# A change to a kernel

A Trainium2 kernel in Tile. Each change is traced through the code before it is run; then its result is given, and at the end why.

## The inputs

From the reference program:

~~~python
D_MODEL = 2048
BATCH = 1
SEQ = 256
DEPTH = 1
HEAD_DIM = 128
NORM_EPS = 1e-6
SB_HEADS = 8
SB_WIDTH = SB_HEADS * HEAD_DIM
SB_BLOCK = 128
CONV_WIDTH = 1024
CONV_KERNEL = 31
SGU_WIDTH = 1024
SGU_GROUPS = 8
SGU_CHUNK = 128
DIL_PATTERNS = ((128, 1), (512, 4), (2048, 16))
DIL_NGROUPS = 3
DIL_SLOTS = 8
DIL_WIDTH = DIL_SLOTS * HEAD_DIM
DIL_BLOCK = 128
N_BRANCH = 4
BRANCH_WIDTH = 1024
IN_SIZES = (SB_WIDTH, SB_WIDTH, SB_WIDTH, SB_WIDTH,
            CONV_WIDTH, CONV_WIDTH, CONV_WIDTH,
            SGU_WIDTH, SGU_WIDTH, SGU_WIDTH,
            DIL_NGROUPS * DIL_WIDTH, DIL_NGROUPS * DIL_WIDTH,
            DIL_WIDTH, DIL_WIDTH)
IN_WIDTH = 18432
kernel_name = "hybrid_sb_conv_sgu_dilated_block"
_first_inputs = setup_inputs
_narrow_inputs = setup_inputs
~~~

The reference program's inputs, by name, type and shape:

~~~text
x: float32 [1, 256, 2048]
norm_g: float32 [1, 2048]
w_in: float32 [1, 2048, 18432]
conv_w: float32 [1, 31, 1024]
conv_b: float32 [1, 1024]
conv_ln_g: float32 [1, 1024]
conv_ln_b: float32 [1, 1024]
sgu_ln_g: float32 [1, 1024]
sgu_ln_b: float32 [1, 1024]
sgu_w: float32 [1, 8, 128, 128]
sgu_b: float32 [1, 8, 128]
w_branch: float32 [1, 4, 1024, 2048]
w_gate: float32 [1, 2048, 8192]
b_gate: float32 [1, 8192]
w_out: float32 [1, 2048, 2048]
final_g: float32 [2048]
~~~

## The kernel

This version passes the check below.

~~~python
from contextlib import ExitStack
import numpy as np
import concourse.bass as bass
import concourse.tile as tile
from concourse import mybir
from concourse._compat import with_exitstack
F32 = mybir.dt.float32
F32R = mybir.dt.float32r
AF = mybir.ActivationFunctionType
ALU = mybir.AluOpType
AX = mybir.AxisListType
P = 128
S = 256
D = 2048
KD = D // P
BW = 1024
KB = BW // P
NH = 8
TAPS = 31
EPS = 1e-6
SCALE = 128 ** -0.5
NEG = -1.0e30
SPLIT_AHEAD = 300
CONV_BEHIND = 100
OFF = dict(a_q=0, a_k=1024, a_v=2048, a_g=3072, b_a=4096, b_b=5120, b_g=6144,
           c_u=7168, c_v=8192, c_g=9216, d_q=10240, d_k=13312, d_v=16384, d_g=17408)
BRANCH = dict(a=0, b=1, c=2, d=3)
def weight_plan():
    plan = []
    def t(name, i):
        plan.append(("in", OFF[name] // P + i))
    def n(name):
        for c in range(2):
            for q in range(4):
                plan.append(("inN", OFF[name] // 512 + c, q))
    def gate(b):
        for i in range(8):
            plan.append(("gate", BRANCH[b] * 16 + 2 * i))
            plan.append(("gate", BRANCH[b] * 16 + 2 * i + 1))
            plan.append(("br", BRANCH[b], i))
    n("d_v")
    for h in range(0, NH, 2):
        t("d_g", h)
        t("d_g", h + 1)
        for hh in (h, h + 1):
            for g in range(3):
                t("d_q", 8 * g + hh)
                t("d_k", 8 * g + hh)
    for i in range(8):
        t("b_a", i)
        t("b_b", i)
    gate("d")
    n("a_v")
    for h in range(0, NH, 2):
        t("a_g", h)
        t("a_g", h + 1)
        for hh in (h, h + 1):
            t("a_q", hh)
            t("a_k", hh)
    for i in range(8):
        t("b_g", i)
    gate("b")
    n("c_v")
    for i in range(8):
        t("c_u", i)
        t("c_g", i)
    gate("a")
    gate("c")
    for c in range(4):
        for q in range(4):
            plan.append(("out", c, q))
    return plan
C_ID, C_TRI, C_ONE, C_NEGM = 0, 128, 256, 384
C_N = 768
V_NG, V_BG, V_CW, V_CB, V_LG, V_LB = 0, 16, 80, 328, 336, 344
V_N = 352
@with_exitstack
def hybrid_block(ctx: ExitStack, tc, w, x, xT, vec, cst, dmask, sgu_wT, sgu_lg, sgu_lb, sgu_b, final_g, out):
    nc = tc.nc
    V, A, T = nc.vector, nc.scalar, nc.tensor
    cp = ctx.enter_context(tc.tile_pool(name="cst", bufs=1))
    big = ctx.enter_context(tc.tile_pool(name="big", bufs=1))
    y_p = ctx.enter_context(tc.tile_pool(name="y", bufs=2))
    t8_p = ctx.enter_context(tc.tile_pool(name="t8", bufs=3))
    st_p = ctx.enter_context(tc.tile_pool(name="st", bufs=3))
    sp_p = ctx.enter_context(tc.tile_pool(name="sp", bufs=5))
    ev_p = ctx.enter_context(tc.tile_pool(name="ev", bufs=2))
    qk_p = ctx.enter_context(tc.tile_pool(name="qk", bufs=6))
    sc_p = ctx.enter_context(tc.tile_pool(name="sc", bufs=3))
    sm_p = ctx.enter_context(tc.tile_pool(name="sm", bufs=4))
    ps_mm = ctx.enter_context(tc.tile_pool(name="psm", bufs=2, space=bass.MemoryType.PSUM))
    ps_2 = ctx.enter_context(tc.tile_pool(name="ps2", bufs=1, space=bass.MemoryType.PSUM))
    ps_s = ctx.enter_context(tc.tile_pool(name="pss", bufs=2, space=bass.MemoryType.PSUM))
    plan = weight_plan()
    pos = [0]
    def load_weights(expect, pieces=1, between=None):
        i = pos[0]
        assert plan[i] == expect, (plan[i], expect)
        pos[0] += 1
        st = st_p.tile([P, 2048], F32, tag="st", name="st")
        n = 2048 // pieces
        for c in range(pieces):
            nc.sync.dma_start(st[:, c * n:(c + 1) * n], w[i][:, c * n:(c + 1) * n])
            if between is not None:
                between(c)
        return st
    def split(hi, lo, src):
        A.activation(hi, src, AF.Copy)
        V.tensor_sub(lo, src, hi.bitcast(F32))
    def next_weights(expect, his=None, los=None):
        st = load_weights(expect)
        res = []
        for c in range(2):
            hi = his[c] if his else sp_p.tile([P, 1024], F32R, tag="hi", name="hi")[:]
            lo = los[c] if los else sp_p.tile([P, 1024], F32R, tag="lo", name="lo")[:]
            with tc.high_priority(SPLIT_AHEAD):
                split(hi, lo, st[:, c * 1024:(c + 1) * 1024])
            res.append((hi, lo))
        return res
    pending = []
    def later(n, fn):
        pending.append([n, fn])
    def tick():
        due = []
        for e in list(pending):
            e[0] -= 1
            if e[0] <= 0:
                pending.remove(e)
                due.append(e[1])
        for fn in due:
            fn()
    def flush():
        while pending:
            tick()
    vec_sb = cp.tile([P, V_N], F32, name="vec_sb")
    nc.scalar.dma_start(vec_sb[:, 0:V_BG], vec[:, 0:V_BG])
    cst_sb = cp.tile([P, C_N], F32, name="cst_sb")
    warm = sm_p.tile([P, 2], F32, tag="rc", bufs=1, name="warm")
    nc.gpsimd.memset(warm[:], 1.0)
    A.activation(warm[:], warm[:], AF.Copy)
    ident = cst_sb[:, C_ID:C_ID + P]
    tri = cst_sb[:, C_TRI:C_TRI + P]
    ones = cst_sb[:, C_ONE:C_ONE + P]
    negm = cst_sb[:, C_NEGM:C_NEGM + 384]
    def rsqrt(dst, src, n, shape):
        w = shape[1]
        sc = ev_p.tile([P, 2, w], F32, tag="bt" if w == S else f"rs{w}", name="rs")
        vp, sq = sc[:, 0, :], sc[:, 1, :]
        V.tensor_scalar(vp, src, 1.0 / n, EPS, op0=ALU.mult, op1=ALU.add)
        A.activation(sq, vp, AF.Sqrt)
        V.reciprocal(dst, sq)
        if shape[1] == 1:
            V.scalar_tensor_tensor(sq, dst, vp, dst, op0=ALU.mult, op1=ALU.mult)
        else:
            V.tensor_mul(sq, dst, dst)
            V.tensor_mul(sq, sq, vp)
        V.tensor_scalar(sq, sq, -0.5, 1.5, op0=ALU.mult, op1=ALU.add)
        V.tensor_mul(dst, dst, sq)
    xt = big.tile([P, KD, S], F32, tag="m16", name="xt")
    xu = [y_p.tile([P, KD, S], F32R, tag="y", name=f"xu{i}") for i in range(2)]
    xhl = big.tile([P, KD, 2 * S], F32R, tag="xhl", name="xhl")
    rstd = sm_p.tile([P, S], F32, tag="mean", bufs=1, name="rstd")
    rstd_n = cp.tile([P, 2], F32, name="rstd_n")
    def load_x(k, n):
        nc.sync.dma_start(xt[:, k:k + n, :], xT[:, k:k + n, :])
    def norm_g(k):
        return vec_sb[:, V_NG + k:V_NG + k + 1]
    def split_x(k):
        A.activation(xu[0][:, k, :], xt[:, k, :], AF.Copy, scale=norm_g(k))
        V.scalar_tensor_tensor(xu[1][:, k, :], xt[:, k, :], norm_g(k), xu[0][:, k, :].bitcast(F32),
                               op0=ALU.mult, op1=ALU.subtract)
    def make_h():
        nc.sync.dma_start(cst_sb[:], cst)
        red = ev_p.tile([P, 2, S], F32, tag="bt", name="red")
        rd2 = ev_p.tile([P, 2, S], F32, tag="bt", name="rd2")
        for q in range(4):
            if q % 2 == 0:
                xsq = t8_p.tile([P, KB, S], F32, tag="t8", name="xsq")
            part = xsq[:, 4 * (q % 2):4 * (q % 2) + 4, :]
            A.activation(part, xt[:, 4 * q:4 * q + 4, :], AF.Square)
            V.tensor_reduce((red if q < 2 else rd2)[:, q % 2, :], part.rearrange("p k t -> p t k"),
                            axis=AX.X, op=ALU.add)
        V.tensor_add(red[:], red[:], rd2[:])
        pp = ps_2.tile([P, 2, 512], F32, tag="a2", name="pp")
        pst, psn = pp[:, 0, :], pp[:, 1, :]
        T.matmul(pst[:, :S], ones, red[:, 0, :], start=True, stop=False)
        T.matmul(pst[:, :S], ones, red[:, 1, :], start=False, stop=True)
        rsqrt(rstd[:], pst[:, :S], float(D), [P, S])
        for q in range(4):
            for k in range(4 * q, 4 * q + 4):
                V.scalar_tensor_tensor(xt[:, k, :], xt[:, k, :], norm_g(k), rstd[:], op0=ALU.mult, op1=ALU.mult)
            ks = slice(4 * q, 4 * q + 4)
            split(xhl[:, ks, 0:S], xhl[:, ks, S:2 * S], xt[:, ks, :])
        for b in range(2):
            T.matmul(psn[:, b:b + 1], rstd[0:1, b * P:(b + 1) * P], ones[0:1, 0:1], start=True, stop=True)
        V.tensor_copy(rstd_n[:], psn[:, 0:2])
    def mm_t(ps, j, weights, rhs, nk):
        for k in range(nk):
            hi, lo = weights[k // 8]
            o = (k % 8) * P
            def full(start, stop):
                T.matmul(ps[:, j, :], hi[:, o:o + P], rhs[:, k, :], start=start, stop=stop)
            def half():
                T.matmul(ps[:, j, 0:S], lo[:, o:o + P], rhs[:, k, 0:S], start=False, stop=False)
            if k < nk - 1:
                full(k == 0, False)
                half()
            else:
                half()
                full(False, True)
    def unit_t(e0, e1):
        ps = ps_mm.tile([P, 2, 512], F32, tag="mm", name="ps")
        mm_t(ps, 0, next_weights(e0), xhl, KD)
        mm_t(ps, 1, next_weights(e1), xhl, KD)
        tick()
        return ps
    def evac(ps, dst):
        bt = ev_p.tile([P, 2, S], F32, tag="bt", name="bt")
        A.activation(bt[:], ps[:, :, S:2 * S], AF.Copy)
        V.tensor_add(dst, ps[:, :, 0:S], bt[:])
    def ft(name, i):
        return ("in", OFF[name] // P + i)
    def proj_t(e0, e1):
        ps = unit_t(e0, e1)
        dst = qk_p.tile([P, 2, S], F32, tag="qk", name="dst")
        evac(ps, dst[:])
        return dst
    def mm_n(ps, weights, k0, lh, first, last, tbs=(0, 1)):
        for kk in range(4):
            hi, lo = weights[kk // 2]
            o = (kk % 2) * 512
            for tb in tbs:
                st = first and kk == 0
                sp = last and kk == 3
                T.matmul(ps[:, tb, :], lh(k0 + kk, 0, tb), hi[:, o:o + 512], start=st, stop=False)
                T.matmul(ps[:, tb, :], lh(k0 + kk, 0, tb), lo[:, o:o + 512], start=False, stop=False)
                T.matmul(ps[:, tb, :], lh(k0 + kk, 1, tb), hi[:, o:o + 512], start=False, stop=sp)
    def x_lh(k, part, tb):
        return xhl[:, k, part * S + tb * P:part * S + (tb + 1) * P]
    def xu_lh(k, part, tb):
        return xu[part][:, k, tb * P:(tb + 1) * P]
    def first_weights(q, expect):
        if q == 0:
            st = load_weights(expect, 4, lambda c: load_x(2 * c, 2) if c < 2 else None)
        elif q == 1:
            st = load_weights(expect, 2, lambda c: load_x(4 + 4 * c, 4))
        else:
            st = load_weights(expect, 1, lambda c: load_x(12, 4) if q == 2 else None)
        n = 512 if q == 0 else 1024
        res = []
        for c in range(2):
            hi = sp_p.tile([P, 1024], F32R, tag="hi", name="hi")[:]
            lo = sp_p.tile([P, 1024], F32R, tag="lo", name="lo")[:]
            for o in range(0, 1024, n):
                for k in range(n // 512):
                    split_x(4 * q + 2 * c + o // 512 + k)
                split(hi[:, o:o + n], lo[:, o:o + n], st[:, c * 1024 + o:c * 1024 + o + n])
            res.append((hi, lo))
        return res
    def proj_n(name, c, step=None, first=False):
        ps = ps_mm.tile([P, 2, 512], F32, tag="mm", name="psn")
        for q in range(4):
            e = ("inN", OFF[name] // 512 + c, q)
            wts = first_weights(q, e) if first and c == 0 else next_weights(e)
            mm_n(ps, wts, 4 * q, xu_lh if first else x_lh, q == 0, q == 3)
            if q % 2:
                tick()
            if step is not None:
                step()
        if first and c == 0:
            make_h()
        return ps
    def proj_v(name, step=None, first=False):
        v = t8_p.tile([P, 2, BW], F32, tag="t8", name="v")
        for c in range(2):
            ps = proj_n(name, c, step=step, first=first)
            for tb in range(2):
                A.activation(v[:, tb, c * 512:(c + 1) * 512], ps[:, tb, :], AF.Copy,
                             scale=rstd_n[:, tb:tb + 1] if first else 1.0)
        return v
    def new_y():
        return y_p.tile([P, KB, 2 * S], F32R, tag="y", name="y")
    def put_y(y, i, n, src):
        A.activation(y[:, i:i + n, 0:S], src, AF.Copy)
        V.tensor_sub(y[:, i:i + n, S:2 * S], src, y[:, i:i + n, 0:S].bitcast(F32))
    def gate_proj(b, y, first=False, sink=None, step=None):
        bi = BRANCH[b]
        for i in range(8):
            gt = proj_t(("gate", bi * 16 + 2 * i), ("gate", bi * 16 + 2 * i + 1))
            for j in range(2):
                c = V_BG + bi * 16 + 2 * i + j
                A.activation(gt[:, j, :], gt[:, j, :], AF.Sigmoid, bias=vec_sb[:, c:c + 1])
            ps = ps_2.tile([P, 2, 512], F32, tag="a2", name="psy")
            wts = next_weights(("br", bi, i))
            for j in range(2):
                mm_t(ps, j, [wts[j]], y, KB)
            tick()
            m = merged[:, 2 * i:2 * i + 2, :]
            yt = qk_p.tile([P, 2, S], F32, tag="qk", name="yt")
            evac(ps, yt[:])
            if first:
                V.tensor_mul(m, yt[:], gt[:])
            else:
                V.tensor_mul(yt[:], yt[:], gt[:])
                if sink is None:
                    V.tensor_add(m, m, yt[:])
                else:
                    V.tensor_add(yt[:], yt[:], m)
                    sink(i, yt)
            if step is not None:
                step()
    vd = proj_v("d_v", first=True)
    nc.gpsimd.dma_start(vec_sb[:, V_BG:], vec[:, V_BG:])
    dm = big.tile([P, KD, S], F32, tag="m16", name="dm")
    dmv = dm[:].rearrange("p a b -> p (a b)")
    nc.gpsimd.dma_start(dmv[:, 0:1152], dmask)
    yd = new_y()
    def d_head(h, sg):
        e0 = sc_p.tile([P, 3, P], F32, tag="e0", bufs=1, name="e0")
        e1 = sc_p.tile([P, 3, S], F32, tag="e1", bufs=1, name="e1")
        sm = sm_p.tile([P, 16], F32, tag="sm", name="sm")
        def scores(g, qk, qs):
            s = ps_s.tile([P, 512], F32, tag="s", name="s")
            T.matmul(s[:, 0:P], qk[:, 0, 0:P], qk[:, 1, 0:P], start=True, stop=True)
            qh, ql, kh, kl = qs[0][:, 0, P:S], qs[1][:, 0, P:S], qs[0][:, 1, :], qs[1][:, 1, :]
            T.matmul(s[:, P:P + S], qh, kh, start=True, stop=False)
            T.matmul(s[:, P:P + S], qh, kl, start=False, stop=False)
            T.matmul(s[:, P:P + S], ql, kh, start=False, stop=True)
            V.tensor_tensor_reduce(e0[:, g, :], s[:, 0:P], dmv[:, g * P:(g + 1) * P], 1.0, -3.0e38,
                                   op0=ALU.add, op1=ALU.max, accum_out=sm[:, g:g + 1])
            V.tensor_tensor_reduce(e1[:, g, :], s[:, P:P + S], dmv[:, 384 + g * S:384 + (g + 1) * S], 1.0, -3.0e38,
                                   op0=ALU.add, op1=ALU.max, accum_out=sm[:, 3 + g:4 + g])
            if g == 2:
                softmax()
        def softmax():
            V.tensor_reduce(sm[:, 6:8], sm[:, 0:6].rearrange("p (b g) -> p b g", b=2), axis=AX.X, op=ALU.max)
            V.tensor_scalar(sm[:, 8:10], sm[:, 6:8], -SCALE, None, op0=ALU.mult)
            for b, e in enumerate((e0, e1)):
                A.activation(e[:], e[:], AF.Exp, bias=sm[:, 8 + b:9 + b], scale=SCALE, accum_out=sm[:, 10 + b:11 + b])
            V.reciprocal(sm[:, 12:14], sm[:, 10:12])
            for b, e in enumerate((e0, e1)):
                V.tensor_add(e[:, 0, :], e[:, 0, :], e[:, 1, :])
                V.tensor_add(e[:, 0, :], e[:, 0, :], e[:, 2, :])
                V.tensor_scalar(e[:, 0, :], e[:, 0, :], sm[:, 12 + b:13 + b], None, op0=ALU.mult)
            later(1, transpose)
        def transpose():
            pT = sc_p.tile([P, 384], F32, tag="pT", bufs=1, name="pT")
            po = ps_2.tile([P, 2, 512], F32, tag="a2", name="po")
            pp, o = po[:, 0, :], po[:, 1, :]
            T.transpose(pp[:, 0:P], e0[:, 0, :], ident)
            T.transpose(pp[:, P:2 * P], e1[:, 0, 0:P], ident)
            T.transpose(pp[:, 2 * P:3 * P], e1[:, 0, P:S], ident)
            A.activation(pT[:], pp[:, 0:384], AF.Copy)
            later(1, lambda: values(pT, o))
        def values(pT, o):
            T.matmul(o[:, 0:S], vd[:, 0, h * P:(h + 1) * P], pT[:, 0:S], start=True, stop=False)
            T.matmul(o[:, P:S], vd[:, 1, h * P:(h + 1) * P], pT[:, S:384], start=False, stop=True)
            V.tensor_mul(sg[:, h % 2, :], o[:, 0:S], sg[:, h % 2, :])
            if h % 2:
                put_y(yd, h - 1, 2, sg[:])
        for g in range(3):
            qk = proj_t(ft("d_q", 8 * g + h), ft("d_k", 8 * g + h))
            qs = [sc_p.tile([P, 2, S], F32R, tag=t, bufs=1, name=t) for t in ("e3", "e4")]
            split(qs[0][:], qs[1][:], qk[:])
            later(1, lambda g=g, qk=qk, qs=qs: scores(g, qk, qs))
    for h0 in range(0, NH, 2):
        sg = proj_t(ft("d_g", h0), ft("d_g", h0 + 1))
        A.activation(sg[:], sg[:], AF.Silu)
        d_head(h0, sg)
        d_head(h0 + 1, sg)
    glu = t8_p.tile([P, KB, S], F32, tag="t8", name="glu")
    cv = t8_p.tile([P, KB, S], F32, tag="t8", name="cv")
    taps = [(i, lag) for i in range(8) for lag in range(TAPS)]
    def conv(n):
        for _ in range(min(n, len(taps))):
            i, lag = taps.pop(0)
            t = V_CW + i * TAPS + TAPS - 1 - lag
            wc = vec_sb[:, t:t + 1]
            dst, src = cv[:, i, lag:S], glu[:, i, 0:S - lag]
            with tc.high_priority(-CONV_BEHIND):
                if lag == 0:
                    V.tensor_scalar(dst, src, wc, vec_sb[:, V_CB + i:V_CB + i + 1], op0=ALU.mult, op1=ALU.add)
                else:
                    V.scalar_tensor_tensor(dst, src, wc, dst, op0=ALU.mult, op1=ALU.add)
    for i in range(8):
        ab = proj_t(ft("b_a", i), ft("b_b", i))
        A.activation(ab[:, 1, :], ab[:, 1, :], AF.Sigmoid)
        V.tensor_mul(glu[:, i, :], ab[:, 0, :], ab[:, 1, :])
        conv(4)
    flush()
    merged = big.tile([P, KD, S], F32, tag="m16", name="merged")
    gate_proj("d", yd, first=True, step=lambda: conv(27))
    def chan_sum(src):
        red = ev_p.tile([P, 2, S], F32, tag="bt", name="red")
        V.tensor_reduce(red[:, 0, :], src.rearrange("p c t -> p t c"), axis=AX.X, op=ALU.add)
        ps = ps_2.tile([P, 2, 512], F32, tag="a2", name="pcs")
        T.matmul(ps[:, 0, 0:S], ones, red[:, 0, :], start=True, stop=True)
        return ps[:, 0, :]
    def bc8(ap):
        return ap.unsqueeze(1).to_broadcast([P, KB, S])
    def conv_norm():
        pm = chan_sum(cv[:])
        mean = sm_p.tile([P, S], F32, tag="mean", bufs=1, name="mean")
        A.activation(mean[:], pm[:, 0:S], AF.Copy, scale=1.0 / BW)
        V.tensor_sub(cv[:], cv[:], bc8(mean[:]))
        csq = t8_p.tile([P, KB, S], F32, tag="t8", name="csq")
        A.activation(csq[:], cv[:], AF.Square)
        pv = chan_sum(csq[:])
        rsqrt(mean[:], pv[:, 0:S], float(BW), [P, S])
        V.tensor_mul(cv[:], cv[:], bc8(mean[:]))
        for i in range(8):
            A.activation(cv[:, i, :], cv[:, i, :], AF.Silu, bias=vec_sb[:, V_LB + i:V_LB + i + 1],
                         scale=vec_sb[:, V_LG + i:V_LG + i + 1])
    one_r = sc_p.tile([P, 2 * P], F32R, tag="e0", bufs=1, name="one_r")
    A.activation(one_r[:], cst_sb[:, C_TRI:C_ONE + P], AF.Copy)
    tri_r, ones_r = one_r[:, 0:P], one_r[:, P:2 * P]
    va = proj_v("a_v", step=None)
    ya = new_y()
    def a_pair(h0):
        sg = proj_t(ft("a_g", h0), ft("a_g", h0 + 1))
        A.activation(sg[:], sg[:], AF.Silu)
        conv(10)
        zm = sc_p.tile([P, 2, 384], F32, tag="e1", bufs=1, name="zm")
        sph = sc_p.tile([P, 2, 384], F32R, tag="e3", bufs=1, name="sph")
        spl = sc_p.tile([P, 2, 384], F32R, tag="e4", bufs=1, name="spl")
        sp = sc_p.tile([P, 2, 384], F32, tag="e2", bufs=1, name="sp")
        def scores(j, qk):
            z = ps_s.tile([P, 512], F32, tag="s", name="z")
            T.matmul(z[:, 0:S], qk[:, 1, 0:P], qk[:, 0, :], start=True, stop=True)
            T.matmul(z[:, S:384], qk[:, 1, P:S], qk[:, 0, P:S], start=True, stop=True)
            V.scalar_tensor_tensor(zm[:, j, :], z[:, 0:384], SCALE, negm, op0=ALU.mult, op1=ALU.add)
            if j:
                A.activation(sp[:], zm[:], AF.Abs)
                A.activation(sp[:], sp[:], AF.Exp, scale=-1.0)
                A.activation(sp[:], sp[:], AF.Ln, bias=1.0)
                V.scalar_tensor_tensor(sp[:], zm[:], 0.0, sp[:], op0=ALU.max, op1=ALU.add)
                split(sph[:], spl[:], sp[:])
                later(1, sums)
        def sums():
            cc = ps_2.tile([P, 2, 512], F32, tag="a2", name="cc")
            for j in range(2):
                c = cc[:, j, :]
                T.matmul(c[:, 0:384], tri_r, sph[:, j, :], start=True, stop=False)
                T.matmul(c[:, P:S], ones_r, sph[:, j, S:384], start=False, stop=False)
                T.matmul(c[:, P:S], ones_r, spl[:, j, S:384], start=False, stop=False)
                T.matmul(c[:, 0:384], tri_r, spl[:, j, :], start=False, stop=True)
                V.tensor_sub(zm[:, j, :], zm[:, j, :], c[:, 0:384])
            A.activation(zm[:], zm[:], AF.Exp)
            later(1, lambda: values(cc[:, 0, :]))
        def values(o):
            for j in range(2):
                h = h0 + j
                T.matmul(o[:, j * S:(j + 1) * S], va[:, 0, h * P:(h + 1) * P], zm[:, j, 0:S],
                         start=True, stop=False)
                T.matmul(o[:, j * S + P:(j + 1) * S], va[:, 1, h * P:(h + 1) * P], zm[:, j, S:384],
                         start=False, stop=True)
            V.tensor_mul(sg[:], o.rearrange("p (j t) -> p j t", j=2), sg[:])
            put_y(ya, h0, 2, sg[:])
        for j in range(2):
            qk = proj_t(ft("a_q", h0 + j), ft("a_k", h0 + j))
            later(1, lambda j=j, qk=qk: scores(j, qk))
            conv(9)
    for h0 in range(0, NH, 2):
        a_pair(h0)
        if h0 == 2:
            conv_norm()
    yb = new_y()
    for i in range(0, 8, 2):
        bg = proj_t(ft("b_g", i), ft("b_g", i + 1))
        A.activation(bg[:], bg[:], AF.Silu)
        V.tensor_mul(bg[:], bg[:], cv[:, i:i + 2, :])
        put_y(yb, i, 2, bg[:])
    flush()
    gate_proj("b", yb)
    swb = t8_p.tile([P, 2, NH, P], F32, tag="t8", name="swb")
    nc.gpsimd.dma_start(swb[:, 0], sgu_wT)
    nc.gpsimd.dma_start(swb[:, 1], sgu_b.unsqueeze(0).to_broadcast([P, NH, P]))
    lgb = t8_p.tile([P, 2, BW], F32, tag="t8", name="lgb")
    nc.gpsimd.dma_start(lgb[:, 0], sgu_lg.to_broadcast([P, BW]))
    nc.gpsimd.dma_start(lgb[:, 1], sgu_lb.to_broadcast([P, BW]))
    nc.gpsimd.affine_select(swb[:, 0], swb[:, 0], pattern=[[0, NH], [1, P]], compare_op=ALU.is_ge, fill=0.0,
                            base=0, channel_multiplier=-1)
    vc = t8_p.tile([P, 2, BW], F32, tag="t8", name="vc")
    for c in range(2):
        ps = proj_n("c_v", c)
        for tb in range(2):
            A.activation(vc[:, tb, c * 512:(c + 1) * 512], ps[:, tb, :], AF.Gelu_apprx_tanh)
    mv = sm_p.tile([P, 2, 2], F32, tag="mv", bufs=1, name="mv")
    bst = sm_p.tile([P, 2, 2, 6], F32, tag="bst", bufs=1, name="bst")
    rc = sm_p.tile([P, 2], F32, tag="rc", bufs=1, name="rc")
    for tb in range(2):
        for c in range(2):
            V.bn_stats(bst[:, tb, c, :], vc[:, tb, c * 512:(c + 1) * 512])
        V.bn_aggr(mv[:, tb, :], bst[:, tb, :, :])
    rsqrt(rc[:], mv[:, :, 1], 1.0, [P, 2])
    for tb in range(2):
        V.tensor_scalar(vc[:, tb, :], vc[:, tb, :], mv[:, tb, 0:1], rc[:, tb:tb + 1],
                        op0=ALU.subtract, op1=ALU.mult)
        V.tensor_mul(vc[:, tb, :], vc[:, tb, :], lgb[:, 0, :])
        V.tensor_add(vc[:, tb, :], vc[:, tb, :], lgb[:, 1, :])
    yc = new_y()
    def c_mix(i, ug):
        pz = ps_s.tile([P, 512], F32, tag="s", name="pz")
        for tb in range(2):
            T.matmul(pz[:, tb * P:(tb + 1) * P], vc[:, tb, i * P:(i + 1) * P], swb[:, 0, i, :], start=True, stop=True)
        zt = ev_p.tile([P, 2, P], F32, tag="bt", name="zt")
        V.tensor_add(zt[:], pz[:, 0:S].rearrange("p (b t) -> p b t", b=2),
                     swb[:, 1, i, :].unsqueeze(1).to_broadcast([P, 2, P]))
        V.tensor_mul(ug[:, 0, :], ug[:, 0, :], zt[:].rearrange("p b t -> p (b t)"))
        V.tensor_mul(ug[:, 0, :], ug[:, 0, :], ug[:, 1, :])
        put_y(yc, i, 1, ug[:, 0:1, :])
    for i in range(8):
        ug = proj_t(ft("c_u", i), ft("c_g", i))
        A.activation(ug[:, 0, :], ug[:, 0, :], AF.Gelu_apprx_tanh)
        A.activation(ug[:, 1, :], ug[:, 1, :], AF.Silu)
        later(2, lambda i=i, ug=ug: c_mix(i, ug))
    gate_proj("a", ya)
    flush()
    mh = y_p.tile([P, KD, S], F32R, tag="y", name="mh")
    ml = [t8_p.tile([P, KB, S], F32R, tag="t8", name=f"ml{i}") for i in range(2)]
    def sink(i, m):
        A.activation(mh[:, 2 * i:2 * i + 2, :], m[:], AF.Copy)
        V.tensor_sub(ml[i // 4][:, 2 * (i % 4):2 * (i % 4) + 2, :], m[:], mh[:, 2 * i:2 * i + 2, :].bitcast(F32))
    gate_proj("c", yc, sink=sink)
    fg = t8_p.tile([P, D], F32, tag="t8", name="fg")
    nc.gpsimd.dma_start(fg[:], final_g.to_broadcast([P, D]))
    r = big.tile([P, 2, D], F32, tag="m16", name="r")
    ss = sm_p.tile([P, 2, 4], F32, tag="ss", bufs=1, name="ss")
    def m_lh(k, part, tb):
        t = mh if part == 0 else ml[k // 8]
        k = k if part == 0 else k % 8
        return t[:, k, tb * P:(tb + 1) * P]
    sq1 = sm_p.tile([P, 2], F32, tag="rc", bufs=1, name="sq1")
    A.activation(sq1[:], ones[:, 0:2], AF.Sqrt)
    wh = big.tile([P, 4, 2, 1024], F32R, tag="xhl", name="wh")
    wl = y_p.tile([P, 2, 2, 1024], F32R, tag="y", name="wl")
    def finish(c, ps, tb):
        cs = slice(c * 512, (c + 1) * 512)
        xr = qk_p.tile([P, 512], F32, tag="qk", name="xr")
        nc.gpsimd.dma_start(xr[:], x[tb * P:(tb + 1) * P, cs])
        V.tensor_add(xr[:], ps[:, tb, :], xr[:])
        sq = ev_p.tile([P, 512], F32, tag="bt", name="sq")
        A.activation(sq[:], xr[:], AF.Square, accum_out=ss[:, tb, c:c + 1])
        V.tensor_mul(r[:, tb, cs], xr[:], fg[:, cs])
    def store(tb):
        sr = sm_p.tile([P, 1], F32, tag="sr", bufs=2, name="sr")
        V.tensor_reduce(sr[:], ss[:, tb, :], axis=AX.X, op=ALU.add)
        rf = sm_p.tile([P, 1], F32, tag="rf", bufs=2, name="rf")
        rsqrt(rf[:], sr[:], float(D), [P, 1])
        for c in range(4):
            cs = slice(c * 512, (c + 1) * 512)
            if c == 3:
                A.activation(r[:, tb, cs], r[:, tb, cs], AF.Copy, scale=rf[:])
            else:
                V.tensor_scalar(r[:, tb, cs], r[:, tb, cs], rf[:], None, op0=ALU.mult)
            (nc.scalar if c % 2 else nc.sync).dma_start(out[tb * P:(tb + 1) * P, cs], r[:, tb, cs])
    for c in range(3):
        ps = ps_mm.tile([P, 2, 512], F32, tag="mm", name="pso")
        for q in range(4):
            mm_n(ps, next_weights(("out", c, q)), 4 * q, m_lh, q == 0, q == 3)
        for tb in range(2):
            finish(c, ps, tb)
    wts = []
    for q in range(4):
        wts.append(next_weights(("out", 3, q), his=[wh[:, q, 0, :], wh[:, q, 1, :]],
                                los=[wl[:, q, 0, :], wl[:, q, 1, :]] if q < 2 else None))
    for tb in range(2):
        ps = ps_mm.tile([P, 2, 512], F32, tag="mm", name="pso")
        for q in range(4):
            mm_n(ps, wts[q], 4 * q, m_lh, q == 0, q == 3, tbs=(tb,))
        finish(3, ps, tb)
        store(tb)
    assert pos[0] == len(plan)
def _layouts(i):
    f = np.float32
    w_in, w_gate, w_br, w_out = (np.asarray(i[n])[0] for n in ("w_in", "w_gate", "w_branch", "w_out"))
    plan = weight_plan()
    w = np.empty((len(plan), P, 2048), f)
    for n, e in enumerate(plan):
        if e[0] in ("in", "gate"):
            m = w_in if e[0] == "in" else w_gate
            w[n] = m[:, e[1] * P:(e[1] + 1) * P].reshape(KD, P, P).transpose(1, 0, 2).reshape(P, 2048)
        elif e[0] == "br":
            m = w_br[e[1]][:, e[2] * 256:(e[2] + 1) * 256]
            w[n] = m.reshape(KB, P, 2, P).transpose(1, 2, 0, 3).reshape(P, 2048)
        else:
            m = w_in if e[0] == "inN" else w_out
            m = m[e[2] * 512:(e[2] + 1) * 512, e[1] * 512:(e[1] + 1) * 512]
            w[n] = m.reshape(4, P, 512).transpose(1, 0, 2).reshape(P, 2048)
    x = np.ascontiguousarray(np.asarray(i["x"])[0])
    xT = np.ascontiguousarray(x.T.reshape(KD, P, S).transpose(1, 0, 2))
    def col(a, n):
        return np.asarray(a).reshape(n, P).T
    vec = np.concatenate([
        col(i["norm_g"], 16), col(i["b_gate"], 64),
        np.asarray(i["conv_w"])[0].reshape(TAPS, KB, P).transpose(2, 1, 0).reshape(P, KB * TAPS),
        col(i["conv_b"], 8), col(i["conv_ln_g"], 8), col(i["conv_ln_b"], 8)], axis=1).astype(f, copy=False)
    r = np.arange(P)
    s, q = r[:, None], np.arange(S)[None, :]
    negm = np.concatenate([np.where(s < q, 0.0, NEG), np.where(s + P < q[:, P:], 0.0, NEG)], axis=1)
    cst = np.concatenate([np.eye(P), r[:, None] >= r[None, :], np.ones((P, P)), negm], axis=1).astype(f)
    dm = []
    for t0, n in ((0, P), (P, S)):
        rel = (r[:, None] + t0) - np.arange(n)[None, :]
        for window, dil in ((128, 1), (512, 4), (2048, 16)):
            dm.append(np.where((rel >= 0) & (rel <= window) & (rel % dil == 0), 0.0, NEG))
    dmask = np.concatenate(dm, axis=1).astype(f)
    return dict(
        w=w, x=x, xT=xT, vec=np.ascontiguousarray(vec), cst=np.ascontiguousarray(cst), dmask=dmask,
        sgu_wT=np.ascontiguousarray(np.asarray(i["sgu_w"])[0].transpose(2, 0, 1)),
        sgu_lg=np.asarray(i["sgu_ln_g"]).reshape(1, BW), sgu_lb=np.asarray(i["sgu_ln_b"]).reshape(1, BW),
        sgu_b=np.asarray(i["sgu_b"])[0], final_g=np.asarray(i["final_g"]).reshape(1, D))
def kernel(**inputs):
    import concourse.bacc as _bacc
    from concourse.bass_utils import run_bass_kernel_spmd as _run
    nc = _bacc.Bacc("TRN2", target_bir_lowering=False, num_devices=1)
    arrays, args = {}, []
    for name, a in _layouts(inputs).items():
        a = np.ascontiguousarray(a)
        arrays[f"in_{name}_dram"] = a
        args.append(nc.dram_tensor(f"in_{name}_dram", a.shape, mybir.dt.from_np(a.dtype), kind="ExternalInput").ap())
    args.append(nc.dram_tensor("out_0_dram", (S, D), F32, kind="ExternalOutput").ap())
    with tile.TileContext(nc, schedule_with_timeline_sim=True) as tc:
        hybrid_block(tc, *args)
    r = _run(nc, [arrays], core_ids=[0])
    return r.results[0]["out_0_dram"].reshape(1, S, D)
~~~

## The check

Each version is built for the chip and then run in the instruction-level simulator with its race detector on. The run must end, and the outputs must be finite and agree with the reference within bounds. A version can fail by a data race, a semaphore race, a deadlock, NaN or inf, wrong values, a read of memory that it has not written, or a refusal by the build. The simulator fills memory that was never written with NaN and refuses most reads of bytes that still belong to an earlier tile. Tile gives a tile its slot at its first write; tiles of one tag take their slots in the order in which the code first writes them, while other ready work may be reordered; a deadlock over slots is found when the kernel is built.

## Change 1, to the kernel above

~~~diff
--- before.py
+++ after.py
@@ -34,11 +34,15 @@
             for q in range(4):
                 plan.append(("inN", OFF[name] // 512 + c, q))
     def gate(b):
-        for i in range(8):
-            plan.append(("gate", BRANCH[b] * 16 + 2 * i))
-            plan.append(("gate", BRANCH[b] * 16 + 2 * i + 1))
-            plan.append(("br", BRANCH[b], i))
+        for c in range(4):
+            for q in range(4):
+                plan.append(("gateN", BRANCH[b] * 4 + c, q))
+            for q in range(2):
+                plan.append(("brN", BRANCH[b], c, q))
     n("d_v")
+    for i in range(8):
+        t("b_a", i)
+        t("b_b", i)
     for h in range(0, NH, 2):
         t("d_g", h)
         t("d_g", h + 1)
@@ -46,10 +50,10 @@
             for g in range(3):
                 t("d_q", 8 * g + hh)
                 t("d_k", 8 * g + hh)
+    gate("d")
     for i in range(8):
-        t("b_a", i)
-        t("b_b", i)
-    gate("d")
+        t("b_g", i)
+    gate("b")
     n("a_v")
     for h in range(0, NH, 2):
         t("a_g", h)
@@ -57,30 +61,27 @@
         for hh in (h, h + 1):
             t("a_q", hh)
             t("a_k", hh)
-    for i in range(8):
-        t("b_g", i)
-    gate("b")
+    gate("a")
     n("c_v")
     for i in range(8):
         t("c_u", i)
         t("c_g", i)
-    gate("a")
     gate("c")
     for c in range(4):
         for q in range(4):
             plan.append(("out", c, q))
     return plan
-C_ID, C_TRI, C_ONE, C_NEGM = 0, 128, 256, 384
-C_N = 768
-V_NG, V_BG, V_CW, V_CB, V_LG, V_LB = 0, 16, 80, 328, 336, 344
-V_N = 352
+C_ID, C_TRI, C_ONE, C_NEGM, C_SEL = 0, 128, 256, 384, 768
+C_N = 784
+V_NG, V_CW, V_CB, V_LG, V_LB = 0, 16, 264, 272, 280
+V_N = 288
 @with_exitstack
-def hybrid_block(ctx: ExitStack, tc, w, x, xT, vec, cst, dmask, sgu_wT, sgu_lg, sgu_lb, sgu_b, final_g, out):
+def hybrid_block(ctx: ExitStack, tc, w, x, xT, vec, bg, cst, dmask, sgu_wT, sgu_lg, sgu_lb, sgu_b, final_g, out):
     nc = tc.nc
     V, A, T = nc.vector, nc.scalar, nc.tensor
     cp = ctx.enter_context(tc.tile_pool(name="cst", bufs=1))
     big = ctx.enter_context(tc.tile_pool(name="big", bufs=1))
-    y_p = ctx.enter_context(tc.tile_pool(name="y", bufs=2))
+    y_p = ctx.enter_context(tc.tile_pool(name="y", bufs=1))
     t8_p = ctx.enter_context(tc.tile_pool(name="t8", bufs=3))
     st_p = ctx.enter_context(tc.tile_pool(name="st", bufs=3))
     sp_p = ctx.enter_context(tc.tile_pool(name="sp", bufs=5))
@@ -88,6 +89,7 @@
     qk_p = ctx.enter_context(tc.tile_pool(name="qk", bufs=6))
     sc_p = ctx.enter_context(tc.tile_pool(name="sc", bufs=3))
     sm_p = ctx.enter_context(tc.tile_pool(name="sm", bufs=4))
+    gt_p = ctx.enter_context(tc.tile_pool(name="gt", bufs=2))
     ps_mm = ctx.enter_context(tc.tile_pool(name="psm", bufs=2, space=bass.MemoryType.PSUM))
     ps_2 = ctx.enter_context(tc.tile_pool(name="ps2", bufs=1, space=bass.MemoryType.PSUM))
     ps_s = ctx.enter_context(tc.tile_pool(name="pss", bufs=2, space=bass.MemoryType.PSUM))
@@ -133,7 +135,7 @@
         while pending:
             tick()
     vec_sb = cp.tile([P, V_N], F32, name="vec_sb")
-    nc.scalar.dma_start(vec_sb[:, 0:V_BG], vec[:, 0:V_BG])
+    nc.scalar.dma_start(vec_sb[:, 0:V_CW], vec[:, 0:V_CW])
     cst_sb = cp.tile([P, C_N], F32, name="cst_sb")
     warm = sm_p.tile([P, 2], F32, tag="rc", bufs=1, name="warm")
     nc.gpsimd.memset(warm[:], 1.0)
@@ -157,7 +159,8 @@
         V.tensor_scalar(sq, sq, -0.5, 1.5, op0=ALU.mult, op1=ALU.add)
         V.tensor_mul(dst, dst, sq)
     xt = big.tile([P, KD, S], F32, tag="m16", name="xt")
-    xu = [y_p.tile([P, KD, S], F32R, tag="y", name=f"xu{i}") for i in range(2)]
+    xuh = y_p.tile([P, KD, S], F32R, tag="y", name="xuh")
+    xul = [t8_p.tile([P, KB, S], F32R, tag="t8", name=f"xul{i}") for i in range(2)]
     xhl = big.tile([P, KD, 2 * S], F32R, tag="xhl", name="xhl")
     rstd = sm_p.tile([P, S], F32, tag="mean", bufs=1, name="rstd")
     rstd_n = cp.tile([P, 2], F32, name="rstd_n")
@@ -166,17 +169,15 @@
     def norm_g(k):
         return vec_sb[:, V_NG + k:V_NG + k + 1]
     def split_x(k):
-        A.activation(xu[0][:, k, :], xt[:, k, :], AF.Copy, scale=norm_g(k))
-        V.scalar_tensor_tensor(xu[1][:, k, :], xt[:, k, :], norm_g(k), xu[0][:, k, :].bitcast(F32),
+        A.activation(xuh[:, k, :], xt[:, k, :], AF.Copy, scale=norm_g(k))
+        V.scalar_tensor_tensor(xul[k // 8][:, k % 8, :], xt[:, k, :], norm_g(k), xuh[:, k, :].bitcast(F32),
                                op0=ALU.mult, op1=ALU.subtract)
     def make_h():
         nc.sync.dma_start(cst_sb[:], cst)
         red = ev_p.tile([P, 2, S], F32, tag="bt", name="red")
         rd2 = ev_p.tile([P, 2, S], F32, tag="bt", name="rd2")
         for q in range(4):
-            if q % 2 == 0:
-                xsq = t8_p.tile([P, KB, S], F32, tag="t8", name="xsq")
-            part = xsq[:, 4 * (q % 2):4 * (q % 2) + 4, :]
+            part = gt_p.tile([P, 4, S], F32, tag="gt", name="xsq")[:]
             A.activation(part, xt[:, 4 * q:4 * q + 4, :], AF.Square)
             V.tensor_reduce((red if q < 2 else rd2)[:, q % 2, :], part.rearrange("p k t -> p t k"),
                             axis=AX.X, op=ALU.add)
@@ -238,7 +239,8 @@
     def x_lh(k, part, tb):
         return xhl[:, k, part * S + tb * P:part * S + (tb + 1) * P]
     def xu_lh(k, part, tb):
-        return xu[part][:, k, tb * P:(tb + 1) * P]
+        t = xul[k // 8][:, k % 8, :] if part else xuh[:, k, :]
+        return t[:, tb * P:(tb + 1) * P]
     def first_weights(q, expect):
         if q == 0:
             st = load_weights(expect, 4, lambda c: load_x(2 * c, 2) if c < 2 else None)
@@ -283,37 +285,66 @@
     def put_y(y, i, n, src):
         A.activation(y[:, i:i + n, 0:S], src, AF.Copy)
         V.tensor_sub(y[:, i:i + n, S:2 * S], src, y[:, i:i + n, 0:S].bitcast(F32))
+    bgr = cp.tile([P, 512], F32R, name="bgr")
+    sel = cp.tile([P, 16], F32R, name="sel")
+    def gate_bias():
+        b = gt_p.tile([P, 512], F32, tag="gt", name="bg_sb")
+        nc.gpsimd.dma_start(b[:], bg)
+        A.activation(sel[:], cst_sb[:, C_SEL:C_SEL + 16], AF.Copy)
+        A.activation(bgr[:], b[:], AF.Copy)
+        V.tensor_sub(bgr[32:64, :], b[32:64, :], bgr[32:64, :].bitcast(F32))
     def gate_proj(b, y, first=False, sink=None, step=None):
         bi = BRANCH[b]
-        for i in range(8):
-            gt = proj_t(("gate", bi * 16 + 2 * i), ("gate", bi * 16 + 2 * i + 1))
-            for j in range(2):
-                c = V_BG + bi * 16 + 2 * i + j
-                A.activation(gt[:, j, :], gt[:, j, :], AF.Sigmoid, bias=vec_sb[:, c:c + 1])
-            ps = ps_2.tile([P, 2, 512], F32, tag="a2", name="psy")
-            wts = next_weights(("br", bi, i))
-            for j in range(2):
-                mm_t(ps, j, [wts[j]], y, KB)
+        def y_lh(k, part, tb):
+            return y[:, k, part * S + tb * P:part * S + (tb + 1) * P]
+        for c in range(4):
+            g = bi * 4 + c
+            ps = ps_mm.tile([P, 2, 512], F32, tag="mm", name="psg")
+            for tb in range(2):
+                T.matmul(ps[:, tb, :], sel[:, g:g + 1].to_broadcast([P, P]), bgr[:], start=True, stop=False)
+            for q in range(4):
+                mm_n(ps, next_weights(("gateN", g, q)), 4 * q, x_lh, False, q == 3)
+                if q % 2:
+                    tick()
+            gt = gt_p.tile([P, 2, 512], F32, tag="gt", name="gt")
+            A.activation(gt[:], ps[:], AF.Sigmoid)
+            psy = ps_2.tile([P, 2, 512], F32, tag="a2", name="psy")
+            for q in range(2):
+                mm_n(psy, next_weights(("brN", bi, c, q)), 4 * q, y_lh, q == 0, q == 1)
             tick()
-            m = merged[:, 2 * i:2 * i + 2, :]
-            yt = qk_p.tile([P, 2, S], F32, tag="qk", name="yt")
-            evac(ps, yt[:])
+            m = merged[:, :, c * 512:(c + 1) * 512]
             if first:
-                V.tensor_mul(m, yt[:], gt[:])
+                V.tensor_mul(m, psy[:], gt[:])
             else:
-                V.tensor_mul(yt[:], yt[:], gt[:])
-                if sink is None:
-                    V.tensor_add(m, m, yt[:])
-                else:
-                    V.tensor_add(yt[:], yt[:], m)
-                    sink(i, yt)
+                V.tensor_mul(gt[:], psy[:], gt[:])
+                V.tensor_add(m, m, gt[:])
+            if sink is not None:
+                later(1, lambda c=c: sink(c))
             if step is not None:
                 step()
     vd = proj_v("d_v", first=True)
-    nc.gpsimd.dma_start(vec_sb[:, V_BG:], vec[:, V_BG:])
+    nc.gpsimd.dma_start(vec_sb[:, V_CW:], vec[:, V_CW:])
     dm = big.tile([P, KD, S], F32, tag="m16", name="dm")
     dmv = dm[:].rearrange("p a b -> p (a b)")
     nc.gpsimd.dma_start(dmv[:, 0:1152], dmask)
+    glu = t8_p.tile([P, KB, S], F32, tag="t8", name="glu")
+    cv = t8_p.tile([P, KB, S], F32, tag="t8", name="cv")
+    taps = [(i, lag) for i in range(8) for lag in range(TAPS)]
+    def conv(n):
+        for _ in range(min(n, len(taps))):
+            i, lag = taps.pop(0)
+            t = V_CW + i * TAPS + TAPS - 1 - lag
+            wc = vec_sb[:, t:t + 1]
+            dst, src = cv[:, i, lag:S], glu[:, i, 0:S - lag]
+            with tc.high_priority(-CONV_BEHIND):
+                if lag == 0:
+                    V.tensor_scalar(dst, src, wc, vec_sb[:, V_CB + i:V_CB + i + 1], op0=ALU.mult, op1=ALU.add)
+                else:
+                    V.scalar_tensor_tensor(dst, src, wc, dst, op0=ALU.mult, op1=ALU.add)
+    for i in range(8):
+        ab = proj_t(ft("b_a", i), ft("b_b", i))
+        A.activation(ab[:, 1, :], ab[:, 1, :], AF.Sigmoid)
+        V.tensor_mul(glu[:, i, :], ab[:, 0, :], ab[:, 1, :])
     yd = new_y()
     def d_head(h, sg):
         e0 = sc_p.tile([P, 3, P], F32, tag="e0", bufs=1, name="e0")
@@ -360,36 +391,16 @@
                 put_y(yd, h - 1, 2, sg[:])
         for g in range(3):
             qk = proj_t(ft("d_q", 8 * g + h), ft("d_k", 8 * g + h))
+            conv(9)
             qs = [sc_p.tile([P, 2, S], F32R, tag=t, bufs=1, name=t) for t in ("e3", "e4")]
             split(qs[0][:], qs[1][:], qk[:])
             later(1, lambda g=g, qk=qk, qs=qs: scores(g, qk, qs))
     for h0 in range(0, NH, 2):
         sg = proj_t(ft("d_g", h0), ft("d_g", h0 + 1))
         A.activation(sg[:], sg[:], AF.Silu)
+        conv(9)
         d_head(h0, sg)
         d_head(h0 + 1, sg)
-    glu = t8_p.tile([P, KB, S], F32, tag="t8", name="glu")
-    cv = t8_p.tile([P, KB, S], F32, tag="t8", name="cv")
-    taps = [(i, lag) for i in range(8) for lag in range(TAPS)]
-    def conv(n):
-        for _ in range(min(n, len(taps))):
-            i, lag = taps.pop(0)
-            t = V_CW + i * TAPS + TAPS - 1 - lag
-            wc = vec_sb[:, t:t + 1]
-            dst, src = cv[:, i, lag:S], glu[:, i, 0:S - lag]
-            with tc.high_priority(-CONV_BEHIND):
-                if lag == 0:
-                    V.tensor_scalar(dst, src, wc, vec_sb[:, V_CB + i:V_CB + i + 1], op0=ALU.mult, op1=ALU.add)
-                else:
-                    V.scalar_tensor_tensor(dst, src, wc, dst, op0=ALU.mult, op1=ALU.add)
-    for i in range(8):
-        ab = proj_t(ft("b_a", i), ft("b_b", i))
-        A.activation(ab[:, 1, :], ab[:, 1, :], AF.Sigmoid)
-        V.tensor_mul(glu[:, i, :], ab[:, 0, :], ab[:, 1, :])
-        conv(4)
-    flush()
-    merged = big.tile([P, KD, S], F32, tag="m16", name="merged")
-    gate_proj("d", yd, first=True, step=lambda: conv(27))
     def chan_sum(src):
         red = ev_p.tile([P, 2, S], F32, tag="bt", name="red")
         V.tensor_reduce(red[:, 0, :], src.rearrange("p c t -> p t c"), axis=AX.X, op=ALU.add)
@@ -411,6 +422,19 @@
         for i in range(8):
             A.activation(cv[:, i, :], cv[:, i, :], AF.Silu, bias=vec_sb[:, V_LB + i:V_LB + i + 1],
                          scale=vec_sb[:, V_LG + i:V_LG + i + 1])
+    conv_norm()
+    flush()
+    gate_bias()
+    merged = big.tile([P, 2, D], F32, tag="m16", name="merged")
+    gate_proj("d", yd, first=True)
+    yb = new_y()
+    for i in range(0, 8, 2):
+        bg = proj_t(ft("b_g", i), ft("b_g", i + 1))
+        A.activation(bg[:], bg[:], AF.Silu)
+        V.tensor_mul(bg[:], bg[:], cv[:, i:i + 2, :])
+        put_y(yb, i, 2, bg[:])
+    flush()
+    gate_proj("b", yb)
     one_r = sc_p.tile([P, 2 * P], F32R, tag="e0", bufs=1, name="one_r")
     A.activation(one_r[:], cst_sb[:, C_TRI:C_ONE + P], AF.Copy)
     tri_r, ones_r = one_r[:, 0:P], one_r[:, P:2 * P]
@@ -419,7 +443,6 @@
     def a_pair(h0):
         sg = proj_t(ft("a_g", h0), ft("a_g", h0 + 1))
         A.activation(sg[:], sg[:], AF.Silu)
-        conv(10)
         zm = sc_p.tile([P, 2, 384], F32, tag="e1", bufs=1, name="zm")
         sph = sc_p.tile([P, 2, 384], F32R, tag="e3", bufs=1, name="sph")
         spl = sc_p.tile([P, 2, 384], F32R, tag="e4", bufs=1, name="spl")
@@ -459,19 +482,10 @@
         for j in range(2):
             qk = proj_t(ft("a_q", h0 + j), ft("a_k", h0 + j))
             later(1, lambda j=j, qk=qk: scores(j, qk))
-            conv(9)
     for h0 in range(0, NH, 2):
         a_pair(h0)
-        if h0 == 2:
-            conv_norm()
-    yb = new_y()
-    for i in range(0, 8, 2):
-        bg = proj_t(ft("b_g", i), ft("b_g", i + 1))
-        A.activation(bg[:], bg[:], AF.Silu)
-        V.tensor_mul(bg[:], bg[:], cv[:, i:i + 2, :])
-        put_y(yb, i, 2, bg[:])
     flush()
-    gate_proj("b", yb)
+    gate_proj("a", ya)
     swb = t8_p.tile([P, 2, NH, P], F32, tag="t8", name="swb")
     nc.gpsimd.dma_start(swb[:, 0], sgu_wT)
     nc.gpsimd.dma_start(swb[:, 1], sgu_b.unsqueeze(0).to_broadcast([P, NH, P]))
@@ -514,14 +528,21 @@
         A.activation(ug[:, 0, :], ug[:, 0, :], AF.Gelu_apprx_tanh)
         A.activation(ug[:, 1, :], ug[:, 1, :], AF.Silu)
         later(2, lambda i=i, ug=ug: c_mix(i, ug))
-    gate_proj("a", ya)
     flush()
     mh = y_p.tile([P, KD, S], F32R, tag="y", name="mh")
     ml = [t8_p.tile([P, KB, S], F32R, tag="t8", name=f"ml{i}") for i in range(2)]
-    def sink(i, m):
-        A.activation(mh[:, 2 * i:2 * i + 2, :], m[:], AF.Copy)
-        V.tensor_sub(ml[i // 4][:, 2 * (i % 4):2 * (i % 4) + 2, :], m[:], mh[:, 2 * i:2 * i + 2, :].bitcast(F32))
+    def sink(c):
+        pt = ps_mm.tile([P, 4, S], F32, tag="mm", name="pt")
+        for f in range(4):
+            for tb in range(2):
+                o = c * 512 + f * P
+                T.transpose(pt[:, f, tb * P:(tb + 1) * P], merged[:, tb, o:o + P], ident)
+        ks = slice(4 * c, 4 * c + 4)
+        A.activation(mh[:, ks, :], pt[:], AF.Copy)
+        kl = 4 * (c % 2)
+        V.tensor_sub(ml[c // 2][:, kl:kl + 4, :], pt[:], mh[:, ks, :].bitcast(F32))
     gate_proj("c", yc, sink=sink)
+    flush()
     fg = t8_p.tile([P, D], F32, tag="t8", name="fg")
     nc.gpsimd.dma_start(fg[:], final_g.to_broadcast([P, D]))
     r = big.tile([P, 2, D], F32, tag="m16", name="r")
@@ -533,7 +554,6 @@
     sq1 = sm_p.tile([P, 2], F32, tag="rc", bufs=1, name="sq1")
     A.activation(sq1[:], ones[:, 0:2], AF.Sqrt)
     wh = big.tile([P, 4, 2, 1024], F32R, tag="xhl", name="wh")
-    wl = y_p.tile([P, 2, 2, 1024], F32R, tag="y", name="wl")
     def finish(c, ps, tb):
         cs = slice(c * 512, (c + 1) * 512)
         xr = qk_p.tile([P, 512], F32, tag="qk", name="xr")
@@ -563,7 +583,7 @@
     wts = []
     for q in range(4):
         wts.append(next_weights(("out", 3, q), his=[wh[:, q, 0, :], wh[:, q, 1, :]],
-                                los=[wl[:, q, 0, :], wl[:, q, 1, :]] if q < 2 else None))
+                                los=[sp_p.tile([P, 1024], F32R, tag="hi", name="wl")[:] for _ in range(2)] if q < 2 else None))
     for tb in range(2):
         ps = ps_mm.tile([P, 2, 512], F32, tag="mm", name="pso")
         for q in range(4):
@@ -577,28 +597,29 @@
     plan = weight_plan()
     w = np.empty((len(plan), P, 2048), f)
     for n, e in enumerate(plan):
-        if e[0] in ("in", "gate"):
-            m = w_in if e[0] == "in" else w_gate
+        if e[0] == "in":
+            m = w_in
             w[n] = m[:, e[1] * P:(e[1] + 1) * P].reshape(KD, P, P).transpose(1, 0, 2).reshape(P, 2048)
-        elif e[0] == "br":
-            m = w_br[e[1]][:, e[2] * 256:(e[2] + 1) * 256]
-            w[n] = m.reshape(KB, P, 2, P).transpose(1, 2, 0, 3).reshape(P, 2048)
         else:
-            m = w_in if e[0] == "inN" else w_out
-            m = m[e[2] * 512:(e[2] + 1) * 512, e[1] * 512:(e[1] + 1) * 512]
+            m = {"inN": w_in, "gateN": w_gate, "out": w_out}[e[0]] if e[0] != "brN" else w_br[e[1]]
+            c, q = e[-2:]
+            m = m[q * 512:(q + 1) * 512, c * 512:(c + 1) * 512]
             w[n] = m.reshape(4, P, 512).transpose(1, 0, 2).reshape(P, 2048)
     x = np.ascontiguousarray(np.asarray(i["x"])[0])
     xT = np.ascontiguousarray(x.T.reshape(KD, P, S).transpose(1, 0, 2))
     def col(a, n):
         return np.asarray(a).reshape(n, P).T
     vec = np.concatenate([
-        col(i["norm_g"], 16), col(i["b_gate"], 64),
+        col(i["norm_g"], 16),
         np.asarray(i["conv_w"])[0].reshape(TAPS, KB, P).transpose(2, 1, 0).reshape(P, KB * TAPS),
         col(i["conv_b"], 8), col(i["conv_ln_g"], 8), col(i["conv_ln_b"], 8)], axis=1).astype(f, copy=False)
     r = np.arange(P)
     s, q = r[:, None], np.arange(S)[None, :]
     negm = np.concatenate([np.where(s < q, 0.0, NEG), np.where(s + P < q[:, P:], 0.0, NEG)], axis=1)
-    cst = np.concatenate([np.eye(P), r[:, None] >= r[None, :], np.ones((P, P)), negm], axis=1).astype(f)
+    sel = (r[:, None] == np.arange(16)) | (r[:, None] == np.arange(16) + 32)
+    cst = np.concatenate([np.eye(P), r[:, None] >= r[None, :], np.ones((P, P)), negm, sel], axis=1).astype(f)
+    bg = np.zeros((P, 512), f)
+    bg[0:16] = bg[32:48] = np.asarray(i["b_gate"])[0].reshape(16, 512)
     dm = []
     for t0, n in ((0, P), (P, S)):
         rel = (r[:, None] + t0) - np.arange(n)[None, :]
@@ -606,7 +627,7 @@
             dm.append(np.where((rel >= 0) & (rel <= window) & (rel % dil == 0), 0.0, NEG))
     dmask = np.concatenate(dm, axis=1).astype(f)
     return dict(
-        w=w, x=x, xT=xT, vec=np.ascontiguousarray(vec), cst=np.ascontiguousarray(cst), dmask=dmask,
+        w=w, x=x, xT=xT, vec=np.ascontiguousarray(vec), bg=bg, cst=np.ascontiguousarray(cst), dmask=dmask,
         sgu_wT=np.ascontiguousarray(np.asarray(i["sgu_w"])[0].transpose(2, 0, 1)),
         sgu_lg=np.asarray(i["sgu_ln_g"]).reshape(1, BW), sgu_lb=np.asarray(i["sgu_ln_b"]).reshape(1, BW),
         sgu_b=np.asarray(i["sgu_b"])[0], final_g=np.asarray(i["final_g"]).reshape(1, D))
~~~

### Trace

1. The diff, in order.
   - Plan: `gate` emits `gateN`/`brN` blocks. `b_a/b_b` moves ahead of the d heads, b before a, and `gate("a")` before `c_v`.
   - Constants: `C_SEL` = 768, `C_N` = 784; `V_BG` gone, `V_N` = 288. New argument `bg`.
   - Pools: `y` goes from bufs=2 to bufs=1; new pool `gt`, bufs=2.
   - First projection: `xuh` in tag `y`, `xul` as two `t8` tiles; the squares go to `gt`.
   - `gate_bias`: fills `bgr` and `sel`.
   - `gate_proj`: token-major, `psg` in tag `mm`, `psy` in `a2`, `gt` in `gt`; the sink is deferred by `later(1, ...)`.
   - `glu`, `cv`, `conv` move before the d heads; `conv_norm()` before `flush()`.
   - `merged` is `[P, 2, D]`. `sink(c)` transposes through `pt` (tag `mm`) into `mh` (tag `y`) and `ml` (tag `t8`).
   - `wl` moves to tag `hi`; `_layouts` follows.

2. Do the plan and code agree? The code runs d_v, b_a/b_b for i=0..7, d heads, gate d, b_g, gate b, a_v, a pairs, gate a, c_v, c_u/c_g, gate c, out. The plan lists the same. Per chunk the code asks `("gateN", bi*4+c, q)` for q=0..3, then `("brN", bi, c, q)` for q=0,1, as listed. `c, q = e[-2:]` yields the right pair for both, and the `brN` blocks of w_br[b] with q<2 together cover 1024 rows. This closes.

3. Offsets: norm_g 16, taps 8*31=248 to 264, then 272, 280, 288. This matches `V_CW`..`V_N`. cst is 128*3+384+16 = 784, equal to `C_N`. Closed.

4. Is the bias right? `bg[0:16] = bg[32:48]`, and `sel` has ones at rows g and g+32. `bgr` rows 0..31 hold the rounded value, rows 32..63 the residual from `V.tensor_sub(bgr[32:64, :], b[32:64, :], bgr[32:64, :].bitcast(F32))`; all three start at partition 32. Row sums give hi+lo in every output partition. `start=True` covers 512 columns of each bank, and `mm_n(..., False, q == 3)` never starts again, so the projection adds to it. The Trainium skill says a `first_mm` matmul clears its bank's bits and later ones accumulate. Each tb has its own bank. Both operands are F32R written by ScalarE or VectorE; the moving count is 512. Is `bg` the input when read? The local `bg = proj_t(...)` rebinds the name only after `gate_bias()` has run. Closed.

5. Start of the kernel, tag `t8`, 3 slots. `xul0` is first written at k=0, `xul1` at k=8, `v` after ps of c=0. That is three. `glu` and `cv` are written after c=1 of d_v, the last reader of `xul`, so they take those slots while `vd` stays.

6. Does `conv_norm()` before `flush()` strand `csq`? Conv calls: 24*9 + 4*9 = 252, at least 248, so every tap is traced. `glu` has no later reader, so `csq` takes its slot while `vd` waits for head 7's values. For `a2`: head 6's `scores(2)`, `transpose` and `values` fall on the three ticks of head 7, so only head 7's `scores(2)` is pending at `conv_norm()`. No `po` is open when `pcs` is written. Closed.

7. Tag `m16`: `dm` is last read in head 7's `scores`, traced by `flush()`, before `merged` is written in gate d. `r` is written after gate c and its flush. Closed.

8. Tag `y`, now one slot, in order xuh, yd, yb, ya, yc, mh. `xuh` is last read in d_v c=0..1; `yd` is first written in a d `values`. `yb` is written after all of gate d's matmuls are traced. `ya` is written in the a pairs, after gate b; `yc` in `c_mix`, after gate a. These five close, since each predecessor's last read comes before the successor's first write in the code.

9. Where is `mh` first written relative to the last read of `yc`? In `gate_proj("c", yc, sink=sink)`, chunk 0 reads `yc` in `mm_n(psy, ..., y_lh, ...)`, then `later(1, lambda c=c: sink(c))` is queued. Chunk 1 issues gateN q=0, q=1, then `if q % 2: tick()`. This runs `sink(0)`, whose `A.activation(mh[:, ks, :], pt[:], AF.Copy)` is the first write of `mh`. The brN matmuls of chunks 1, 2 and 3, which still read `yc`, come after it in the code. `mh` needs the only `y` slot, and `yc` gives it up only after its chunk 3 matmuls.

10. Could reordering save it, with the later `yc` reads scheduled while the `mh` copy waits? Follow tag `mm` with its 2 slots. First-write order is psg0, psg1, pt0, psg2, pt1, psg3, pt2: `sink(0)` falls inside chunk 1 after psg1's first write, `sink(1)` inside chunk 2, `sink(2)` inside chunk 3.
    - psg0 and psg1 take both slots. psg0 is freed by its sigmoid; pt0 takes that slot.
    - pt0's readers are the copy into `mh`, blocked, and `V.tensor_sub(ml..., pt[:], mh...)`, which depends on `mh`. pt0 is held.
    - psg1 finishes and is freed; psg2 takes the slot, finishes and is freed; pt1 takes it. pt1's readers also write or read `mh`. Both slots are now held.
    - psg3 has no slot.

11. Can chunk 3's brN matmuls run without psg3? Their weights follow the four gateN blocks of chunk 3 in tags `st` (3), `hi` and `lo` (5 each). The gateN blocks need 8 `hi` tiles, and each is freed only by matmuls into psg3. After five, no `hi` slot is left, so brN's `hi` tiles never come. `psy` of chunk 3 is thus never computed and `yc` is never released.
    The ring is: mh waits for yc, yc for brN chunk 3, brN for the gateN weights, these for psg3, psg3 for pt0/pt1, and these for mh.

12. Is there another `y` slot? The pool line reads `tc.tile_pool(name="y", bufs=1)`, and `mh` has no bufs of its own. With the old two buffers, `mh` could follow the branch before `yc`; here it cannot.

13. Remaining places. `ml0`/`ml1` follow swb/lgb/vc in `t8`, whose last readers are in `c_mix`, traced by the flush before. `pt` is 4*256*4 = 4 KiB, two banks, with each f32 transpose inside one bank; PSUM totals 4+2+2 = 8 banks. SBUF: `y` drops 16 KiB while `gt` adds 8 KiB and `bgr` 2 KiB, so it shrinks. `wl` takes 4 of 5 `hi` slots, while that phase's his go to `wh`. No fault here. `sel[:, g:g+1].to_broadcast([P, P])` as a stationary operand has column step 0; the Trainium skill gives FWL's step range as -1,023 to 1,024, which includes 0. A builder refusal there is not shown by any line.

14. Weighing: layout, bias and accumulation hold. The one finding is the slot ring of steps 9 to 12, which does not depend on timing, since tag order is fixed and neither `y` nor `mm` has spare slots. It should be met when the kernel is built, as a deadlock over slots, before any value is computed. The forecast is a deadlock.

Verdict before the run: it deadlocks (chance of passing: 4 in 100).

### Result

The version deadlocked.

~~~text
DeadlockException: Deadlock detected!
Tile xr_11415 (needed by I-11416, InstDMACopy from kernel.py::560) is waiting for a slot of tag 'qk' of pool 'qk' (bufs=6); all of that tag's slots are held by xr_11024, xr_11030, xr_11173, xr_11179, xr_11322, xr_11328.
Tile mh_9985 (needed by I-10280, InstActivation from kernel.py::541) is waiting for a slot of tag 'y' of pool 'y' (bufs=1); all of that tag's slots are held by y_9184.
Tile psg_10646 (needed by I-10647, InstMatmult from kernel.py::304) is waiting for a slot of tag 'mm' of pool 'psm' (bufs=2); all of that tag's slots are held by pt_10271, pt_10494.
Tile st_10833 (needed by I-10834, InstDMACopy from kernel.py::105) is waiting for a slot of tag 'st' (without tag= or offset=, a tile's tag is its name) of pool 'st' (bufs=3); all of that tag's slots are held by st_10728, st_10762, st_10799.
Tile hi_10734 (needed by I-10736, InstActivation from kernel.py::110) is waiting for a slot of tag 'hi' (without tag= or offset=, a tile's tag is its name) of pool 'sp' (bufs=5); all of that tag's slots are held by hi_10651, hi_10655, hi_10685, hi_10689, hi_10730.
If the tiles on a line above must be live at the same time, raise bufs= for their tag or give some of them another tag.
  line 644, in kernel: with tile.TileContext(nc, schedule_with_timeline_sim=True) as tc:
~~~

## Trying a fix

Steps 9 to 11 found this fault. mh_9985 waits for the 'y' slot held by y_9184; psg_10646 waits for pt_10271 and pt_10494; hi_10734 waits behind five gateN tiles. Every sink must be traced after chunk 3's last read of yc; another 16 KiB slot lacks room.

~~~diff
--- before.py
+++ after.py
@@ -320,5 +320,5 @@
                 V.tensor_add(m, m, gt[:])
             if sink is not None:
-                later(1, lambda c=c: sink(c))
+                later(12, lambda c=c: sink(c))
             if step is not None:
                 step()
~~~

Chunk 0's sink is queued with nine ticks of gate c to come, so a count of 12 leaves all four sinks to flush(), in order. Then mh and every pt are first written after yc's last read, and r still follows merged's last read. No tile grows. What remains untried is the tail and the numbers: transposes, wl in 'hi', and the broadcast bias operand. Those close on paper, so passing is likely. Chance of passing: 86 in 100.

The patched version passed the check.

The run confirms that tracing all four sinks in `flush()` breaks the ring, and that the bias and the transposes give values within bounds; the patched version was not run on a chip. It cures the fault, and gives up tracing `sink(0)` to `sink(2)` inside gate c. "Every sink must be traced after chunk 3's last read of yc" is stricter than the slot rule, which asks only that those reads can finish while `mh` waits. By the code, a `sink(0)` traced in chunk 3 after `psg`'s first write would hold no slot that the remaining reads of `yc` need; no run shown tried this.

## Why change 1 failed

A tile takes its slot at its first write, and a tag has only `bufs` slots, so with `bufs=1` every read of `yc` has to be able to finish before `mh` is first written. The rule comes from the stated slot behaviour and the message. Before the change tag `y` had two slots: gate a was traced before gate c, so `mh` could take `ya`'s slot while gate c still read `yc`.

On a chip. The build stops while the instructions are being ordered, so no program exists and nothing reaches a chip.

The trace in hindsight. The forecast was right, by the right cause. Step 9 decided it, by placing `mh`'s first write before later reads of `yc`; steps 10 and 11 closed the ring.

Step 13 is false where it says of swb/lgb/vc that their "last readers are in `c_mix`": `lgb` is last read by `V.tensor_add(vc[:, tb, :], vc[:, tb, :], lgb[:, 1, :])`, before `c_mix`. The `t8` conclusion still stands, since that read too precedes `ml`.

Step 13 also left the builder's view of `sel[:, g:g+1].to_broadcast([P, P])` as the stationary operand without a deciding line. The patched version keeps that line and passes, so the build accepts it.

To carry over. When a pool is cut to one buffer and a deferred callback makes the first write of that tag's next tile, find the tick at which it runs and check that every read of the present holder is already traced. If not, follow the callback's source tiles to see whether their held slots block those reads.
